# A change to a kernel

A Trainium2 kernel in raw Bass. Each change is traced through the code before it is run; then its result is given, and at the end why.

## The inputs

From the reference program:

~~~python
D_MODEL = 1024
BATCH = 1
SEQ = 1024
DEPTH = 1
N_META = 16
GRID_W = 64
HEAD_DIM = 64
N_Q_HEADS = 8
N_KV_HEADS = 2
GQA_GROUP = N_Q_HEADS // N_KV_HEADS
ATTN_WIDTH = N_Q_HEADS * HEAD_DIM
KV_WIDTH = N_KV_HEADS * HEAD_DIM
FOURIER_GROUPS = 8
FOURIER_GROUP_DIM = 64
FOURIER_WIDTH = FOURIER_GROUPS * FOURIER_GROUP_DIM
MIX_WIDTH = FOURIER_WIDTH + ATTN_WIDTH
IN_WIDTH = 2 * FOURIER_WIDTH + ATTN_WIDTH + 2 * KV_WIDTH + ATTN_WIDTH
SPLIT_POINTS = (FOURIER_WIDTH, 2 * FOURIER_WIDTH, 2 * FOURIER_WIDTH + ATTN_WIDTH,
                2 * FOURIER_WIDTH + ATTN_WIDTH + KV_WIDTH,
                2 * FOURIER_WIDTH + ATTN_WIDTH + 2 * KV_WIDTH)
Q_BLOCK = 128
ROPE_THETA = 10000.0
AXIS_ROT_DIM = HEAD_DIM // 2
AXIS_N_FREQ = AXIS_ROT_DIM // 2
EPS = 1e-6
ATT_HEADS = 8
ATT_WIDTH = ATT_HEADS * HEAD_DIM
CONV_GROUPS = 8
CONV_WIDTH = D_MODEL - ATT_WIDTH
CONV_K = 3
FFN_CONV_K = 3
D_FF = 2816
RMS_EPS = 1e-6
_drawn_inputs = setup_inputs
def setup_inputs(seed=0):
    out = dict(first_inputs(seed))
    for name, value in second_inputs(seed + 1).items():
        if name != "x":
            out[name + "_2"] = value
    return out
def setup_inputs(seed=0):
    import zlib
    import numpy as np
    out = dict(_drawn_inputs(seed))
    spreads = {}
    factors = {'b_fmix': 4.271, 'q_norm_g': 8.0, 'k_norm_g': 8.0}
    for name, (base, spread) in spreads.items():
        noise = np.random.default_rng([zlib.crc32(name.encode()), seed]).standard_normal(out[name].shape)
        drawn = base * np.exp(spread * noise) if base else spread * noise
        out[name] = __import__('jax').numpy.asarray(drawn.astype(out[name].dtype))
    for name, factor in factors.items():
        out[name] = (out[name] * factor).astype(out[name].dtype)
    return out
~~~

## The kernel

This version passes the check below. Parts that the changes do not touch are left out, as marked.

~~~python
from contextlib import ExitStack
import concourse.bass as bass
import numpy as np
from concourse import mybir
F32 = mybir.dt.float32
F32R = mybir.dt.float32r
ALU = mybir.AluOpType
ACT = mybir.ActivationFunctionType
AX = mybir.AxisListType.X
P = 128
D = 1024
KT = D // P
# ... lines 13 to 23 left out
FOLDS = 521
REST = FOLDS - 4 * P
REST_HI = 32
REST_LO = 64
# ... lines 28 to 64 left out
C_FIN = 0
C_DFT = C_FIN + 4
# ... lines 67 to 123 left out
        first = 2 * TT * s - 1 if s else 0
# ... lines 125 to 136 left out
MIX = mix_units()
# ... lines 138 to 178 left out
A11, S1, S2, A12, S3, S4, A22 = range(7)
# ... lines 180 to 203 left out
def two_block_kernel(nc, a, const, scratch, out):
    ctx = ExitStack()
    with ctx:
        S = {name: ctx.enter_context(nc.semaphore(name)) for name in SEMS}
        TM = tm_signals()
        base = (nc.sbuf_base + 63) // 64 * 64
        def at(name, shape, first, dt=F32):
# ... lines 211 to 217 left out
        IDENT = at("ident", [P, P], c0)
# ... lines 219 to 238 left out
        for block_uses, first in (((N_A1,), R2 + 9216), ((N_A2, N_A4), R2 + 10240)):
# ... lines 240 to 246 left out
        FC = at("f_in", [P, 2, 2, 4, FW], R2, F32R)
        FCT = at("f_in_rest", [P, 2, FW], R2 + 8192, F32R)
# ... lines 249 to 252 left out
        FSUM = at("fold_sum", [P, 2, 2, FOLDS], R2 + 11296)
# ... lines 254 to 326 left out
        TSUM = at("ffn_in_sums", [P, 4, 2, 4, FW], R1 + 16384, F32R)
# ... lines 328 to 339 left out
        PB = ctx.enter_context(nc.psum_tensor("psum", [P, 8, 512], F32))
# ... lines 341 to 350 left out
        def plain(r):
            return r.bitcast(F32)
        def raw_operand(m, o):
            if o in (S2, S3, S4):
                return WSUM[:, (S2, S3, S4).index(o), :]
            chunk = int(o in (S1, A22))
            first = QUARTER * int(o in (A12, A22))
# ... lines 358 to 361 left out
        def moved(o, x):
            k, h = {A11: (0, 0), A12: (1, 0), S4: (1, 1)}.get(o, (None, None))
            if k is None:
                return TSUM[:, {S1: 0, S2: 1, S3: 2, A22: 3}[o], x, :, :]
# ... lines 366 to 399 left out
            else:
                eng.wait_ge(S["mix_half"], u + 1)
        def branch_pair(f, br):
            turn = 2 * f + 2 if br else max(2 * f - 1, 0)
            return (0, 1, 3, 2)[turn % 4]
        def mix_bank(h):
# ... lines 406 to 413 stand in the diff
        w_dram = weight_chunks(a, const)
        block = ctx.enter_context(nc.Block())
        def x_tile(t):
            return a["x"][0, P * t:P * t + P, :] if t < TT else a["meta_tokens"]
        def small_loads(sp):
# ... lines 419 to 429 left out
        def _(sp):
            sp.dma_start(IDENT[:, :], const["ident"]).then_inc(S["consts"], 16)
# ... lines 432 to 470 left out
            def load_pair(m):
                if m == 0:
                    sp.wait_ge(S["w_split"], C_UP + 4)
                elif m == 1:
# ... lines 475 to 493 left out
            def load_mid(n):
                half, j = divmod(n, FT)
                if n < 4:
                    sp.wait_ge(S["up_used"], fast_done(FAST - 1, S2))
# ... lines 498 to 528 left out
        def _(pool):
            def split(c, s, hi, lo, width, staged, free, used="w_used"):
# ... lines 531 to 534 left out
                pool.tensor_tensor(hi[:, w:width], WS[:, s, w:width], ZERO[:, :], ALU.add)
                pool.tensor_scalar(hi[:, 0:w], WS[:, s, 0:w], 1.0, 0.0, ALU.mult, ALU.add).then_inc(S["w_hi"], 1)
                pool.wait_ge(S["w_hi"], c + 1)
                pool.tensor_tensor(lo[:, 0:width], WS[:, s, 0:width], plain(hi[:, 0:width]),
                                   ALU.subtract).then_inc(S["w_split"], 1)
            pool.memset(ONE[:, 1:2], 1.0).then_inc(S["zero_set"], 1)
            pool.memset(ZERO[:, :], 0.0).then_inc(S["zero_set"], 1)
            pool.wait_ge(S["zero_set"], 2)
            peeled = C_KV + 4
            staged = [0, 0]
            for c in range(peeled):
                staged[c % 2] += 16 * len(w_dram[c][1])
                if c == C_FIN:
# ... lines 548 to 553 stand in the diff
            pool.memset(plain(VV[:, 0:TT, :, DH:2 * DH]), 1.0).then_inc(S["vv_set"], 1)
            pool.wait_ge(S["vv_set"], 2)
            pool.memset(plain(VV[0:META, TT, :, DH:2 * DH]), 1.0).then_inc(S["vv_set"], 1)
            pool.memset(plain(VV[META_LO:META_LO + META, TT, :, DH:2 * DH]), 1.0).then_inc(S["vv_set"], 1)
            pool.wait_ge(S["vv_set"], 4)
            def run(c_from, c_to, parts):
# ... lines 560 to 580 left out
            def gated_lo(p):
                row, col, buf = pair_place(p)
                pool.wait_ge(S["o_hi"], p + 1)
                pool.tensor_tensor(MIXA[row, 1, p // 8, col], OT[row, buf, :], plain(MIXA[row, 0, p // 8, col]),
                                   ALU.subtract).then_inc(S["o_lo"], 1)
            pool.wait_ge(S["pr_t"], KTILES + TT)
            pool.memset(plain(PTM[:, :]), 0.0).then_inc(S["pt_zero"], 1)
            pool.wait_ge(S["pt_zero"], 1)
            for i in range(STEPS):
# ... lines 590 to 595 left out
                pool.tensor_scalar(PTM[META_VLO:META_VLO + META, t], plain(PTM[0:META, t]), 1.0, 0.0,
                                   ALU.mult, ALU.add).then_inc(S["pt_meta"], 1)
# ... lines 598 to 623 left out
            def weight_sums(m):
# ... lines 625 to 629 left out
                a11, a12, a21, a22 = (raw_operand(m, o) for o in (A11, A12, S1, A22))
                s2, s3, s4 = (raw_operand(m, o) for o in (S2, S3, S4))
                pool.tensor_tensor(s3, a11, a21, ALU.subtract).then_inc(S["up_sum"], 1)
                pool.wait_ge(S["up_sum"], 4 * m + 1)
                pool.tensor_tensor(a21, a21, a22, ALU.add).then_inc(S["up_sum"], 1)
                pool.wait_ge(S["up_sum"], 4 * m + 2)
                pool.tensor_tensor(s2, a21, a11, ALU.subtract).then_inc(S["up_sum"], 1)
                pool.wait_ge(S["up_sum"], 4 * m + 3)
                pool.tensor_tensor(s4, a12, s2, ALU.subtract).then_inc(S["up_sum"], 1)
            def operand_lo(m, o):
                hi, lo = fast_slot(o)
                pool.wait_ge(S["up_hi"], fast_done(m, o))
                pool.tensor_tensor(lo, raw_operand(m, o), plain(hi), ALU.subtract).then_inc(S["up_lo"], 1)
# ... lines 643 to 646 left out
            for n, o in enumerate((S1, A12, S4, A22)):
# ... lines 648 to 652 left out
        def _(pe):
# ... lines 654 to 662 left out
            def transpose_tile(n, n0, first_use, rows=P):
# ... lines 664 to 666 left out
                for h in range(2):
                    for k in range(4 * h, 4 * h + 4):
                        ins = pe.transpose(pair_tiles(n % 2)[:, k, 0:rows], XN[first_use][0:rows, n % 2, P * k:P * k + P],
                                           IDENT[0:rows, 0:rows])
                    ins.then_inc(S["nt_mm"], 1)
            def tm_units(t0, units, c0, chunks, ncols, stat, before=None, after=None, follows=False, lead=1,
                         paired=True):
                def part(u, j):
# ... lines 675 to 690 left out
                    elif j == chunks - 1:
# ... lines 692 to 711 left out
            def fm_unit(c, mov, banks, between=None, halves=range(2)):
                pe.wait_ge(S["w_split"], c + 1)
                sh, sl = slot(c)
                for h in halves:
                    for k in range(KT):
# ... lines 717 to 721 left out
                        elif c == C_AGATE + 3 and k == KT - 1:
# ... lines 723 to 728 left out
            def fin_unit(n):
# ... lines 730 to 734 left out
                if n >= 2:
                    pe.wait_ge(S["fi_free"], n - 1)
                sh, sl = slot(C_FIN + f)
                for k in range(KT):
                    if n == 0 and k % 4 == 0:
                        pe.wait_ge(S["nt_free"], 5 + k // 4)
                    mh, ml = (A1[:, x, k, HALF * c:HALF * (c + 1)] for x in range(2))
# ... lines 742 to 756 stand in the diff
            for k in range(KT):
                ins = pe.transpose(pair_tiles(3)[:, k, :], GCOL[:, k:k + 1].broadcast_to([P, P]), IDENT[:, :])
            ins.then_inc(S["vec_t"], 1)
            for t, idle in ((TT, 1), (0, 0), (1, 2)):
                first_tile(t)
                for _ in range(idle):
                    pe.matmul(PB[:, 5, 0:P], IDENT[:, :], IDENT[:, :], start=True, stop=True)
# ... lines 764 to 768 left out
            for i in range(3):
                ins = pe.transpose(PB[:, 7, VROWS * i:VROWS * (i + 1)], VROW[:, i, :], IDENT[0:VROWS, 0:VROWS])
# ... lines 771 to 788 left out
            pe.wait_ge(S["fi_free"], len(FIN))
            for h in range(2):
                for m, (kind, ct) in enumerate(DFT_UNITS):
                    c = C_DFT + 2 * h + kind
# ... lines 793 to 796 left out
                    if h == 0:
                        if m == 2:
                            turn_folded(3)
                        pe.wait_ge(S["fc_lo"], 3 * ct + 3)
# ... lines 801 to 803 left out
                    for i in range(2):
                        sh, sl = (FC[:, x, kind, 2 * h + i, P * ct:P * ct + P] for x in range(2))
                        vh, vl = (v[:, HALF * i:HALF * (i + 1)] for v in (mh, ml))
                        three(dst, sh, sl, vh, vl, i == 0, False)
                    ins = pe.matmul(dst, FCT[0:REST_ROWS, kind, P * ct:P * ct + P], TAIL[0:REST_ROWS, 2 * h + kind, :],
# ... lines 809 to 821 left out
            def kv_unit(u):
                rows = tokens_of(u)[1]
                pe.wait_ge(S["tm_free"], T_KV + u - 3)
                for j in range(2):
# ... lines 826 to 834 left out
                    elif j:
                        ins.then_inc(S["tm_mm"], 1)
            def turn_k(u):
# ... lines 838 to 841 left out
                for g in range(KV_HEADS):
                    ins = pe.transpose(turned_k(u)[:, g, 0:rows], KRQ[0:rows, u % 2, DH * g:DH * g + DH], IDENT[0:rows, 0:rows])
                ins.then_inc(S["pr_t"], 1)
            def turn_q(u):
# ... lines 846 to 848 left out
                elif u == 0:
# ... lines 850 to 852 left out
                for g in range(HEADS):
                    ins = pe.transpose(pair_tiles(u % 2)[0:DH, g, :], RQ[:, (KTILES + u) % 2, DH * g:DH * g + DH],
                                       IDENT[:, :])
# ... lines 856 to 864 left out
            for f in range(4):
                if f == 1:
                    settle(tm=T_Q)
                elif f == 3:
# ... lines 869 to 890 left out
            def turn_probs(i, groups=range(3)):
                pe.wait_ge(S["sc_exp"], 3 * i + 3)
                for g in groups:
                    if i:
                        pe.wait_ge(S["pt_lo"], 3 * (i - 1) + g + 1)
                    for kt in range(4 * g, min(4 * g + 4, KTILES)):
                        first, rows = tokens_of(kt)
                        ins = pe.transpose(PB[0:rows, 3 + g, P * (kt % 4):P * (kt % 4) + P],
                                           PR[:, i % 2, first:first + rows], IDENT[:, :])
# ... lines 900 to 1117 left out
            def fast_pair(i, q, sums={}):
                bank = quadrants(q)
                for o in range(7):
# ... lines 1121 to 1123 left out
                    if o in (S2, S3, S4):
                        pe.wait_ge(S["up_copy"], i * 8 + (4 * q + {S2: 1, S3: 3, S4: 2}[o]))
                    to = {A11: (1, 1), S1: (0, 1), S2: (1, 1), A12: (0, 0), S3: (1, 1), S4: (0, 1), A22: (1, 0)}[o]
                    product(q, o, bank[to], o in (A11, S1, A12, A22))
            for q in range(2):
                pe.wait_ge(S["fm_free"], U_UP + 2 * q + 2)
                fast_pair(0, q, {S1: 1, S2: 2, S3: 3, A22: 4} if q == 0 else {})
# ... lines 1131 to 1141 left out
            for half in range(2):
# ... lines 1143 to 1172 left out
                for t in range(4):
                    for s in range(FT - 4, FT):
# ... lines 1175 to 1184 left out
                        elif s == FT - 1:
                            ins.then_inc(S["dn_mm"], 1)
        @block.scalar
        def _(act):
            chain = [0]
            jobs = [0, 0]
            def mark(ins):
                chain[0] += 1
                ins.then_inc(S["a_chain"], 1)
                return chain[0]
            def link(ins):
                act.wait_ge(S["a_chain"], mark(ins))
# ... lines 1197 to 1200 left out
            def guess(rows, col, n, scale, by_vector, step=1):
# ... lines 1202 to 1205 left out
                link(act.activation(ln, ss, ACT.Ln, bias=EPS, scale=scale))
                jobs[0] += 1
                act.activation(yy, ln, ACT.Exp, scale=-0.5).then_inc(S["rs_y"], 1)
            def guess_pair(s):
                if s == 0 or s == TT:
                    guess(P, s if s == 0 else 7 + s, 1, 1.0 / D, False)
                elif s < TT:
# ... lines 1213 to 1225 left out
            def first_square(t):
                rows = tokens_of(t)[1]
                act.wait_ge(S[f"rows_in{t}"], 16)
                link(act.activation(JUNK0[0:rows, :], XALL[0:rows, t, :], ACT.Square, accum_out=SS[0:rows, t:t + 1]))
# ... lines 1230 to 1238 left out
            def fin_out(n):
                f, c = FIN[n]
                if c == 3:
                    act.wait_ge(S["w_used"], C_FIN + f + 1)
                else:
                    act.wait_ge(S["fi_mm"], n + 1)
                act.activation(FRAW[:, f, HALF * c:HALF * (c + 1)], fin_bank(n), ACT.Copy).then_inc(S["fi_free"], 1)
            def folded_hi(f):
# ... lines 1247 to 1257 stand in the diff
            first_guess(FIRST[0])
            first_square(0)
            first_guess(FIRST[1])
            first_square(1)
            first_guess(FIRST[2])
# ... lines 1263 to 1379 left out
            def a_gate_half(h):
# ... lines 1381 to 1387 left out
                link(act.activation(e, PB[:, 2 * A_GATE_PAIRS[3] + h, :], ACT.Exp, scale=-1.0))
                link(act.activation(e, e, ACT.Ln, bias=ONE[:, 1:2]))
# ... lines 1390 to 1513 left out
            act.activation(IDR[:, :], IDENT[:, :], ACT.Copy).then_inc(S["causal_set"], 1)
            act.wait_ge(S["x1_stored"], 16 * TT)
            act.wait_ge(S["nt_free"], 2 * N_A4)
            def stack_hi(u, h):
                kind, cols = MIX[u][0], slice(FW * h, FW * h + FW)
# ... lines 1519 to 1604 left out
            conv_ends = [max(place for place, of in DONE.items() if (MIX.index(("cb", f)), 1) in of)[0] for f in range(4)]
# ... lines 1606 to 1611 left out
            for i in range(STEPS + 1):
# ... lines 1613 to 1628 left out
                elif i % (2 * TT) == 4 and i > 2 * TT:
# ... lines 1630 to 1676 left out
            for s in range(TT + LAG):
                if s < TT:
                    mix_out(TT + s)
                if s < TT:
                    act.wait_ge(S["tm_free"], T_OUT2 + TT + s + 1)
                    link(act.activation(JUNK2[:, :], Y[:, s, :], ACT.Square, accum_out=SS[:, s:s + 1]))
                if s >= LAG:
                    hi_of_tile(N_A4 + s - LAG, A4, s - LAG)
                if 1 <= s <= TT:
# ... lines 1686 to 1690 left out
                    link(act.activation(JUNK2[:, :], Y[:, t, :], ACT.Square, accum_out=SS[:, 8 + t:9 + t]))
# ... lines 1692 to 1704 left out
            def classic_first(f, g):
                act.wait_ge(S["w_used"], C_UP + 2 * f + g + 1)
                unit_first(f, g, pair((2 * f + g + 2) % 4))
            def sum_hi(n, op):
                act.wait_ge(S["t_sum"], n + 1)
                act.activation(TSUM[:, op, 0, :, :], TRAW[:, op, 1, :, :], ACT.Copy).then_inc(S["t_hi"], 1)
            def operand_hi(m, o):
                if m:
                    act.wait_ge(S["up_used"], fast_done(m - 1, o))
                else:
                    act.wait_ge(S["w_used"], C_UP + (0 if o < 4 else 3 if o < 6 else 4))
                if o in SUM_TURN:
                    act.wait_ge(S["up_sum"], 4 * m + SUM_TURN[o])
                else:
                    act.wait_ge(S[f"up_in{m % 2}"], 32 * (m // 2 + 1))
                act.activation(fast_slot(o)[0], raw_operand(m, o), ACT.Copy).then_inc(S["up_hi"], 1)
            def product_copy(m, o):
                i, (row, col) = {A11: (0, (1, 1)), S1: (1, (0, 1)), S2: (2, (1, 1)), S3: (3, (1, 1))}[o]
# ... lines 1723 to 1728 left out
            def mid_hi(half, s, i=0):
                if s >= 4 or not isinstance(i, int):
                    act.wait_ge(S["w_used"], i * 4 + (s + C_DOWN + FT * half - 3))
                elif half:
                    act.wait_ge(S["w_used"], C_DOWN + FT - 4)
                act.activation(FS[:, s % 2, 0, s % 4 // 2, :], mid_again(half, s, i), ACT.Copy).then_inc(S["dn_hi"], 1)
            def last_hi(half, j):
# ... lines 1736 to 1761 stand in the diff
                                mid_hi(0, j)
                        act.wait_ge(S["up_whole"], 4 * m + 3)
# ... lines 1764 to 1770 stand in the diff
            gelu(FT - 1)
            def load_x2(m):
                act.dma_start(XF[:, m % 2, :], scratch["x2"][P * m:P * m + P, :]).then_inc(S[f"res_in{m % 2}"], 16)
            def finish(half, s):
                if s < 4:
                    link(act.activation(JUNK3[:, :], Y2[:, s, :], ACT.Square, accum_out=SS[:, s:s + 1]))
# ... lines 1777 to 1783 left out
            act.wait_ge(S["up_used"], fast_done(FAST - 1, A22))
# ... lines 1785 to 1810 left out
            for t in range(4):
                down_ready(act, 1, t)
                link(act.activation(JUNK3[:, :], pair(t), ACT.Square, accum_out=SS[:, t:t + 1]))
# ... lines 1814 to 1820 left out
            for h in range(2):
                cols = slice(FW * h, FW * h + FW)
                act.wait_ge(S["f_out"], TT + h)
                act.dma_start(out[0, N_TOK - P:N_TOK, cols], Y2[:, 3, cols]).then_inc(S["f_stored"], 16)
            act.wait_ge(S["f_stored"], 16 * (TT + 1))
        @block.vector
        def _(v):
            chain = [0]
            jobs = [0]
            def mark(ins):
                chain[0] += 1
                ins.then_inc(S["v_chain"], 1)
                return chain[0]
            def link(ins):
                v.wait_ge(S["v_chain"], mark(ins))
            def refine(rows, col, n, scale, dst, step=1):
# ... lines 1837 to 1839 left out
                mark(v.tensor_scalar(m, ss, scale, EPS, ALU.mult, ALU.add))
                link(v.scalar_tensor_tensor(out=ya, in0=y, scalar=-0.5, in1=y, op0=ALU.mult, op1=ALU.mult))
                link(v.tensor_tensor(yb, ya, m, ALU.mult))
                link(v.scalar_tensor_tensor(out=dst, in0=yb, scalar=1.5, in1=y, op0=ALU.add, op1=ALU.mult))
# ... lines 1844 to 1846 left out
            def refine_pair(s):
                if s == 0 or s == TT:
                    refine(P, s if s == 0 else 7 + s, 1, 1.0 / D, RX)
                elif s < TT:
# ... lines 1851 to 1857 left out
            def lo_of_tile(n, dst, first, rows=P):
                by_half = n in (N_A1 + 1, N_A1 + 2, N_A4 + TT - 1)
                for ks in (slice(0, 4), slice(4, KT)) if by_half else (slice(0, KT),):
                    v.wait_ge(S["nt_hi"], 2 * n + ks.stop // 4)
                    v.tensor_tensor(dst[:, 1, ks, first:first + rows], pair_tiles(n % 2)[:, ks, 0:rows],
                                    plain(dst[:, 0, ks, first:first + rows]), ALU.subtract)\
# ... lines 1864 to 1878 left out
            def fold(f):
                if f >= 2:
                    v.wait_ge(S["ft_mm"], 3 * (f - 1))
                v.wait_ge(S["fi_free"], 13 + f)
                u, both, e = FRAW[:, f, :], FSUM[:, f % 2, :, :], FEVEN
                if f:
                    v.wait_ge(S["fold_sum"], 2 * f - 1)
                mark(v.tensor_copy(e[:, 0:FOLD + 1:FOLD], u[:, 0:FOLD + 1:FOLD]))
                mark(v.tensor_tensor(e[:, 1:FOLD], u[:, 1:FOLD], u[:, POS - 1:FOLD:-1], ALU.add))
                link(v.tensor_tensor(u[:, POS - 1:FOLD:-1], u[:, 1:FOLD], u[:, POS - 1:FOLD:-1], ALU.subtract))
                v.tensor_copy(both[:, 0, HALF:HALF + 1], e[:, HALF:HALF + 1])
                v.tensor_tensor(both[:, 0, 0:HALF], e[:, 0:HALF], e[:, FOLD:HALF:-1], ALU.subtract)
                v.tensor_tensor(both[:, 0, HALF + 1:FOLDS], e[:, HALF - 1::-1], e[:, HALF + 1:FOLDS],
                                ALU.add).then_inc(S["fold_sum"], 1)
                v.tensor_copy(both[:, 1, HALF - 1:HALF], u[:, 3 * HALF:3 * HALF + 1])
                v.tensor_tensor(both[:, 1, 0:HALF - 1], u[:, POS - 1:3 * HALF:-1], u[:, FOLD + 1:3 * HALF], ALU.add)
                v.tensor_tensor(both[:, 1, HALF + 1:FOLDS], u[:, 3 * HALF:POS], u[:, 3 * HALF:FOLD:-1],
                                ALU.subtract).then_inc(S["fold_sum"], 1)
            def folded_lo(f):
# ... lines 1898 to 1908 stand in the diff
            first_norm(TT)
            first_refine(FIRST[1])
            first_norm(0)
            first_refine(FIRST[2])
            first_norm(1)
            first_lo(TT)
# ... lines 1915 to 1930 left out
            v.memset(plain(FCT[:, :, :]), 0.0).then_inc(S["rest_zero"], 1)
            v.wait_ge(S["vec_t"], 3)
            v.tensor_copy(VEC[:, :, :], PB[:, 7, 0:3 * VROWS].rearrange("p (i m) -> p i m", i=3)).then_inc(S["vec_done"], 1)
            for i in range(2):
                v.wait_ge(S["cw_hi"], i + 1)
                v.tensor_tensor(CW[:, 1, i, :, :], PB[:, i, :].rearrange("p (j n) -> p j n", j=4),
                                plain(CW[:, 0, i, :, :]), ALU.subtract).then_inc(S["cw_done"], 1)
            v.wait_ge(S["tail_hi"], 1)
            v.tensor_tensor(TAIL[REST_HI:REST_LO, :, :], TAILR[REST_HI:REST_LO, :, :], plain(TAIL[REST_HI:REST_LO, :, :]),
                            ALU.subtract).then_inc(S["tail_done"], 1)
            v.wait_ge(S["rope_in"], 48)
            link(v.tensor_scalar(GAINS[:, 0, :], GAINS[:, 0, :], -DH ** -0.5, None, ALU.mult))
            for q in range(2):
# ... lines 1944 to 1947 left out
                mark(v.tensor_tensor(ROPE[:, 2 * q + 1, :, :].rearrange("p t (f e) -> p t f e", e=2),
                                     ROPER[:, 1, :, :].rearrange("p t (f e) -> p t f e", e=2), swapped, ALU.mult))
            v.wait_ge(S["v_chain"], chain[0])
            for x in range(2):
                v.memset(FSUM[:, x, 1, HALF:HALF + 1], 0.0).then_inc(S["rest_zero"], 1)
# ... lines 1953 to 1959 left out
            for h in range(2):
                for m in range(8):
# ... lines 1962 to 1966 left out
                    v.tensor_tensor(DE[:, kind, 1, ct, :], PB[:, tm_bank(n), 0:HALF],
                                    plain(DE[:, kind, 0, ct, :]), ALU.subtract).then_inc(S["tm_free"], 1)
# ... lines 1969 to 1971 left out
                for j in range(4):
# ... lines 1973 to 1975 left out
                    v.tensor_tensor(FT1[:, j, k0 + 2 * skip - META:k0 + 2 * HALF - META:2], CHA[:, j % 2, skip:HALF],
                                    PB[:, tm_bank(n + 1), skip:HALF], ALU.subtract).then_inc(S["tm_free"], 1)
                    last = POS - k0 - META
                    v.tensor_tensor(FT1[:, j, last:last - 2 * (HALF - drop):-2], CHA[:, j % 2, 0:HALF - drop],
                                    PB[:, tm_bank(n + 1), 0:HALF - drop], ALU.add).then_inc(S["tm_free"], 1)
# ... lines 1981 to 1985 left out
            def rotate_rest(n, m, q, t, rows, nh, src, YN, YC, YS, RQ):
# ... lines 1987 to 1995 left out
                else:
                    link(ins)
                mark(v.tensor_tensor(heads(YC[0:rows, 0:w]), heads(YN[0:rows, 0:w]),
                                     ROPE[0:rows, 2 * q, t, :].unsqueeze(1).broadcast_to([rows, nh, DH]), ALU.mult))
                link(v.tensor_tensor(pairs(YS[0:rows, 0:w]), pairs(YN[0:rows, 0:w])[:, :, :, ::-1],
# ... lines 2001 to 2004 left out
                v.tensor_tensor(RQ[0:rows, m % 2, 0:w], YC[0:rows, 0:w], YS[0:rows, 0:w], ALU.add).then_inc(S["pr_rope"], 1)
            def k_rotate(u):
                rotate_rest(T_KV + u, u, 1, u, tokens_of(u)[1], KV_HEADS, KV[:, u, :], KYN, KYC, KYS, KRQ)
            def k_lo(u):
                first, rows = tokens_of(u)
                v.wait_ge(S["kv_khh"], 2 * u + 2)
                for x in range(2):
                    v.tensor_tensor(KLL[DH * x:DH * x + DH, :, first:first + rows], turned_k(u)[:, :, 0:rows],
                                    plain(KHH[0:DH, :, first:first + rows]), ALU.subtract).then_inc(S["kv_kll"], 1)
            for u in range(KTILES):
# ... lines 2015 to 2018 left out
                mark(v.tensor_tensor(v_lo,
                                     KV[0:rows, u, P:2 * P].rearrange("p (g d) -> p g d", g=KV_HEADS),
                                     plain(VV[0:rows, u, :, 0:DH]), ALU.subtract))
# ... lines 2022 to 2027 left out
            for b in (KHH, KLL):
                v.tensor_copy(b[:, :, POS:KEYS], plain(b[:, :, 0:KEYS - POS])).then_inc(S["kdup"], 1)
# ... lines 2030 to 2036 left out
            def q_lo(u):
                cols = slice(P * u, P * u + P)
                v.wait_ge(S["pr_hi"], u + 1)
                v.tensor_tensor(QS[DH:P, :, cols], pair_tiles(u % 2)[0:DH, :, :], plain(QS[0:DH, :, cols]),
                                ALU.subtract).then_inc(S["pr_done"], 1)
# ... lines 2042 to 2059 left out
            def probs_lo(i, groups=range(3)):
                t = i % 4
                for g in groups:
                    v.wait_ge(S["pt_hi"], 3 * i + g + 1)
                    if g == 2:
                        v.tensor_tensor(PTM[META_LO:META_ROWS, P * t:P * t + P], PB[0:META, 5, 0:P],
                                        plain(PTM[0:META, P * t:P * t + P]), ALU.subtract).then_inc(S["pt_lo"], 1)
                    else:
                        kts = slice(4 * g, 4 * g + 4)
                        v.tensor_tensor(PT[:, 1, kts, P * t:P * t + P], PB[:, 3 + g, :].rearrange("p (k n) -> p k n", n=P),
                                        plain(PT[:, 0, kts, P * t:P * t + P]), ALU.subtract).then_inc(S["pt_lo"], 1)
# ... lines 2071 to 2099 left out
            for f in range(4):
                v.wait_ge(S["mf_hi"], f + 1)
                v.tensor_tensor(MIXF[:, 1, f, :], MFR[:, f, :], plain(MIXF[:, 0, f, :]), ALU.subtract).then_inc(S["mf_done"], 1)
# ... lines 2103 to 2105 left out
            def residual(m):
# ... lines 2107 to 2109 left out
                v.tensor_tensor(H[:, u, FW * c:FW * c + FW], PB[:, tm_bank(T_OUT + m), :], XR[:, m % 2, :],
                                ALU.add).then_inc(S["tm_free"], 1)
# ... lines 2112 to 2126 left out
            def values_lo(pair_of_heads, x):
                first = P * pair_of_heads + DH * x
                v.wait_ge(S["vh_hi"], 2 * pair_of_heads + x + 1)
                v.tensor_tensor(VH[:, :, x, 1, :], VR[:, :, first:first + DH], plain(VH[:, :, x, 0, :]),
                                ALU.subtract).then_inc(S["vh_set"], 1)
            def stack_lo(u, h):
                kind, n = MIX[u]
                cols = slice(FW * h, FW * h + FW)
                v.wait_ge(S["st_a"], 12 * n + (2 * (h + 1) if kind == "q" else 4 + 4 * (h + 1)))
                for x in range(2):
                    r = DH * x
                    if kind == "q":
                        v.scalar_tensor_tensor(out=QS2[x][DH - r:P - r, cols], in0=mix_bank(h)[r:r + DH, :],
                                               scalar=DH ** -0.5, in1=plain(QS2[x][r:r + DH, cols]),
                                               op0=ALU.mult, op1=ALU.subtract).then_inc(S["st_v"], 1)
                    else:
                        for q in (r, DH - r):
                            v.tensor_tensor(KLL2[x][q:q + DH, cols], mix_bank(h)[r:r + DH, :],
                                            plain(KHH2[x][r:r + DH, cols]), ALU.subtract).then_inc(S["st_v"], 1)
            def exponent(i):
# ... lines 2147 to 2153 left out
                link(v.scalar_tensor_tensor(out=soft[:, first:last + 1], in0=z, scalar=0.0, in1=l, op0=ALU.max, op1=ALU.add))
                link(v.tensor_tensor_scan(ZL[:, i % 2, n - 1::-1], ONE[:, 0:1].broadcast_to([P, n]),
                                          soft[:, last:first - 1 if first else None:-1], 0.0, ALU.mult, ALU.add))
                v.tensor_tensor(s, z, l, ALU.subtract).then_inc(S["z_e"], 1)
            def weights_lo(i, g):
# ... lines 2159 to 2164 left out
                cols = slice(P * (t % 2), P * (t % 2) + P)
                v.tensor_tensor(WT[:, 1, 4 * g:4 * g + w, cols], PB[:, 4, 0:P * w].rearrange("p (k n) -> p k n", n=P),
                                plain(WT[:, 0, 4 * g:4 * g + w, cols]), ALU.subtract).then_inc(S["wt_lo"], 1)
            def attended2(p):
# ... lines 2169 to 2174 left out
                v.tensor_tensor(AT[row, p % 2, :], PB[DH:P, 5, 0:PAIR], AT[row, p % 2, :], ALU.add).then_inc(S["at_out"], 1)
            nf = 2 * FT
            def evacuate(place):
                for u, h in DONE.get(place, ()):
                    kind, f = MIX[u]
                    cols = slice(FW * h, FW * h + FW)
                    if kind in ("q", "k"):
                        stack_lo(u, h)
                    elif kind == "cx":
# ... lines 2184 to 2187 left out
                    elif kind == "cb":
                        mix_ready(v, u, h)
                        v.wait_ge(S["cv_y"], 6 * f + 3 * h + 3)
                        v.tensor_tensor(CY[:, cols], mix_bank(h), CY[:, cols], ALU.mult).then_inc(S["mix_v"], 1)
            def conv_pass(f, h, tap):
                cols = slice(FW * h, FW * h + FW)
                taken = PROD[:, 2 - tap + FW * h:2 - tap + FW * h + FW]
                weight = VEC[:, 2 - tap, nf + f:nf + f + 1]
                if tap == 0:
# ... lines 2197 to 2199 left out
                    v.tensor_scalar(CY[:, cols], taken, weight, None, ALU.mult).then_inc(S["cv_y"], 1)
                else:
                    v.wait_ge(S["cv_y"], 6 * f + 3 * h + tap)
                    v.scalar_tensor_tensor(out=CY[:, cols], in0=taken, scalar=weight, in1=CY[:, cols],
                                           op0=ALU.mult, op1=ALU.add).then_inc(S["cv_y"], 1)
# ... lines 2205 to 2212 left out
            for i in range(STEPS + 1):
# ... lines 2214 to 2233 left out
                elif i % (2 * TT) == 5 and i > 2 * TT:
                    values_lo(i // (2 * TT), 1)
            attended2(PAIRS - 1)
            for f in range(4):
                v.wait_ge(S["ct_hi"], f + 1)
                v.tensor_tensor(CTC[1][:, f, :], CTR[:, f, :], plain(CTC[0][:, f, :]), ALU.subtract).then_inc(S["ct_done"], 1)
            for f in range(4):
                v.wait_ge(S["as_hi"], f + 1)
                v.tensor_tensor(ATC[1][:, f, :], ATR[:, f, :], plain(ATC[0][:, f, :]), ALU.subtract).then_inc(S["as_done"], 1)
            for f in range(KT):
# ... lines 2244 to 2251 left out
                v.tensor_tensor(MT[:, 0, :], MT[:, 0, :], MT[:, 1, :], ALU.add).then_inc(S["mg_t"], 1)
                v.wait_ge(S["mr_hi"], f + 1)
                v.tensor_tensor(MR[:, 1, f, :], MT[:, 0, :], plain(MR[:, 0, f, :]), ALU.subtract).then_inc(S["mr_done"], 1)
            v.wait_ge(S["gains_in"], 64)
            for s in range(TT + LAG):
# ... lines 2257 to 2259 left out
                if s < TT:
                    link(v.scalar_tensor_tensor(out=Y[:, s, :], in0=Y[:, s, :], scalar=RX[:, s:s + 1], in1=GP[:, :],
                                                op0=ALU.mult, op1=ALU.mult))
                    v.wait_ge(S[f"res_in{s % 2}"], X1_IN + 16 * (s // 2 + 1))
                    v.tensor_tensor(Y[:, s, :], Y[:, s, :], XRR[:, s % 2, :], ALU.add).then_inc(S["x2_out"], 1)
# ... lines 2265 to 2268 left out
            def quarter(k, h, x):
                return plain(A4[:, x, 4 * k:4 * k + 4, FW * h:FW * h + FW])
            def summed(op, x):
                return TRAW[:, op, x, :, :]
            def difference(op, of, less):
                mark(v.tensor_tensor(summed(op, 1), quarter(*of, 0), quarter(*less, 0), ALU.subtract))
                link(v.tensor_tensor(summed(op, 0), quarter(*of, 1), quarter(*less, 1), ALU.subtract))
                v.tensor_tensor(summed(op, 1), summed(op, 1), summed(op, 0), ALU.add).then_inc(S["t_sum"], 1)
            def less_sum(op, of, less, after):
# ... lines 2278 to 2283 stand in the diff
            def taps(f, g, source, done):
                w1, w0 = (VEC[:, x, f + FT * g:f + FT * g + 1] for x in (1, 0))
                n = 2 * f + g + 1
                v.wait_ge(S["up_c"], n)
                v.scalar_tensor_tensor(out=UB[:, g, 1:N_TOK], in0=source[:, 0:N_TOK - 1], scalar=w1,
                                       in1=UB[:, g, 1:N_TOK], op0=ALU.mult, op1=ALU.add).then_inc(S["up_s"], 1)
                v.wait_ge(S["up_s"], n)
                v.scalar_tensor_tensor(out=UB[:, g, 2:N_TOK], in0=source[:, 0:N_TOK - 2], scalar=w0,
                                       in1=UB[:, g, 2:N_TOK], op0=ALU.mult, op1=ALU.add).then_inc(S[done], 1)
# ... lines 2293 to 2299 left out
            def whole(m, to, i, sem, value):
                bank = PB[:, quadrants(m)[to], :]
                v.wait_ge(S[sem], value)
                v.tensor_tensor(bank, bank, part_copy(m, i), ALU.add).then_inc(S["up_whole"], 1)
            def mid_lo(half, s, i=0):
                v.wait_ge(S["dn_hi"], i * 4 + (s + FT * half + 1))
                v.tensor_tensor(FS[:, s % 2, 1, s % 4 // 2, :], FR[:, s % 4, :], plain(FS[:, s % 2, 0, s % 4 // 2, :]),
                                ALU.subtract).then_inc(S["dn_lo"], 1)
            v.wait_ge(S["x2_stored"], 16 * TT)
            v.wait_ge(S["nt_free"], 2 * (N_A4 + TT))
# ... lines 2310 to 2323 stand in the diff
                v.wait_ge(S["up_copy"], 4 * m + 1)
                whole(m, (0, 0), 0, "up_used", fast_done(m, A12))
                gated_mid(CLASSIC + m - 1)
                whole(m, (1, 1), 1, "up_copy", 4 * m + 4)
                if m == FAST - 1:
                    for j in range(4):
                        mid_lo(0, j)
                whole(m, (0, 1), 2, "up_used", fast_done(m, S4))
                whole(m, (1, 0), 3, "up_used", fast_done(m, A22))
# ... lines 2333 to 2336 left out
            def finish(half, s):
                m = 4 * half + s
                refine(P, s, 1, 1.0 / D, RSTD)
                link(v.scalar_tensor_tensor(out=Y2[:, s, :], in0=Y2[:, s, :], scalar=RSTD[:, s:s + 1],
                                            in1=GL[:, :], op0=ALU.mult, op1=ALU.mult))
                v.wait_ge(S[f"res_in{m % 2}"], X2_IN + 16 * (m // 2 + 1))
                v.tensor_tensor(Y2[:, s, :], Y2[:, s, :], XF[:, m % 2, :], ALU.add).then_inc(S["f_out"], 1)
            def last_lo(half, j):
                v.wait_ge(S["dn_hi"], FT * half + j + 1)
                v.tensor_tensor(FSL[:, j - FT + 4, 1, :], FR[:, j % 4, :],
                                plain(FSL[:, j - FT + 4, 0, :]), ALU.subtract).then_inc(S["dn_lo"], 1)
# ... lines 2348 to 2367 left out
            for t in range(4):
                m = 4 + t
                refine(P, t, 1, 1.0 / D, RSTD)
                for h in range(2 if t == 3 else 1):
                    cols = slice(FW * h, FW * h + FW) if t == 3 else slice(0, D)
                    link(v.scalar_tensor_tensor(out=Y2[:, t, cols], in0=pair(t)[:, cols], scalar=RSTD[:, t:t + 1],
                                                in1=GL[:, cols], op0=ALU.mult, op1=ALU.mult))
                    if h == 0:
                        v.wait_ge(S[f"res_in{m % 2}"], X2_IN + 16 * (m // 2 + 1))
                    v.tensor_tensor(Y2[:, t, cols], Y2[:, t, cols], XF[:, m % 2, cols], ALU.add).then_inc(S["f_out"], 1)
def weight_chunks(a, const):
    def token_major(w, first, n, order=None):
# ... lines 2380 to 2394 left out
    first = {"q": 0, "k": 512, "cb": 1536, "cc": 2048, "cx": 2560, "ga": 3072, "gc": 4096}
# ... lines 2396 to 2401 left out
def constants():
# ... lines 2403 to 2424 left out
    for kind in range(2):
        place = np.concatenate([np.arange(HALF) + kind, np.arange(HALF + kind, -1 + kind, -1)])
        for h in range(2):
# ... lines 2428 to 2436 left out
            for first in (0, REST_HI, REST_LO):
                tail[first:first + REST, 2 * h + kind] = table[2 * P:2 * P + REST]
# ... lines 2439 to 2462 left out
~~~

## The check

Each version is built for the chip and then run in the instruction-level simulator with its race detector on. The run must end, and the outputs must be finite and agree with the reference within bounds. A version can fail by a data race, a semaphore race, a deadlock, NaN or inf, wrong values, a read of memory that it has not written, or a refusal by the build. The simulator fills memory that was never written with NaN and refuses most reads of bytes that still belong to an earlier tile.

## Change 1, to the kernel above

~~~diff
--- before.py
+++ after.py
@@ -406,8 +406,13 @@
             return PB[:, 6 + h, :]
         def fin_bank(n):
             return PB[:, 4 + n % 2, 0:HALF]
-        def folded(h, i):
-            return PB[:, h, P * i:P * i + P]
+        def folded_bank(f, h):
+            return (3, 7)[h] if f == 1 else h
+        def folded(f, h, i):
+            return PB[:, folded_bank(f, h), P * i:P * i + P]
+        def folded_rest(f):
+            first = 2 * P * int(f == 1)
+            return PB[0:REST, 2, first:first + 2 * P].rearrange("p (h n) -> p h n", n=P)
         scratch = dict(scratch)
         for name, shape in (("gates", (2, D, N_TOK)), ("att", (512, N_TOK)), ("conv", (512, N_TOK)), ("ffn_mid", (FF, N_TOK))):
             scratch[name] = nc.dram_tensor(f"scratch_{name}", shape, F32, kind="Internal").ap()
@@ -548,6 +553,8 @@
                     pool.wait_ge(S["v_chain"], REFINE * 3)
                 elif c == C_DFT:
                     pool.wait_ge(S["fold_sum"], 2)
+                elif c == C_DFT + 2:
+                    pool.wait_ge(S["fold_sum"], 8)
                 split(c, c % 2, *slot(c), w_dram[c][0], staged[c % 2], c - 3 if c >= 4 else None)
             pool.wait_ge(S["tm_free"], T_KV)
             pool.memset(plain(VV[:, TT, :, :]), 0.0).then_inc(S["vv_set"], 1)
@@ -742,15 +749,15 @@
                     ins = three(fin_bank(n), sh[:, P * k:P * k + P], sl[:, P * k:P * k + P], mh, ml, k == 0, k == KT - 1)
                 ins.then_inc(S["w_used" if c == 3 else "fi_mm"], 1)
             def turn_folded(f):
-                if f:
-                    pe.wait_ge(S["fc_lo"], 3 * f)
+                if f >= 2:
+                    pe.wait_ge(S["fc_lo"], 3 * (2 * f - 3))
                 for h in range(2):
                     pe.wait_ge(S["fold_sum"], 2 * f + h + 1)
                     for i, first in enumerate(TWICE):
-                        ins = pe.transpose(folded(h, i), FSUM[:, f % 2, h, first:first + P], IDENT[:, :])
+                        ins = pe.transpose(folded(f, h, i), FSUM[:, f % 2, h, first:first + P], IDENT[:, :])
                     ins.then_inc(S["ft_mm"], 1)
                 for h in range(2):
-                    ins = pe.transpose(folded(2, h)[0:REST, :], FSUM[:, f % 2, h, 2 * P:2 * P + REST], IDENT[:, :])
+                    ins = pe.transpose(folded_rest(f)[:, h, :], FSUM[:, f % 2, h, 2 * P:2 * P + REST], IDENT[:, :])
                 ins.then_inc(S["ft_mm"], 1)
             pe.transpose(PB[:, 4, 0:KT], GROW[:, :], IDENT[0:KT, 0:KT]).then_inc(S["vec_t"], 1)
             pe.wait_ge(S["vec_done"], 1)
@@ -1247,11 +1254,11 @@
                 cols = slice(P * f, P * f + P)
                 for h in range(2):
                     act.wait_ge(S["ft_mm"], 3 * f + h + 1)
-                    act.activation(FC[:, 0, h, :, cols], PB[:, h, :].rearrange("p (i n) -> p i n", n=P),
+                    act.activation(FC[:, 0, h, :, cols], PB[:, folded_bank(f, h), :].rearrange("p (i n) -> p i n", n=P),
                                    ACT.Copy).then_inc(S["fc_hi"], 1)
                 act.wait_ge(S["ft_mm"], 3 * f + 3)
                 act.wait_ge(S["rest_zero"], 1)
-                rest = PB[0:REST, 2, 0:2 * P].rearrange("p (h n) -> p h n", n=P)
+                rest = folded_rest(f)
                 act.activation(FCT[0:REST, :, cols], rest, ACT.Copy).then_inc(S["fc_hi"], 1)
                 act.activation(FCT[REST_HI:REST_HI + REST, :, cols], rest, ACT.Copy).then_inc(S["fc_rest"], 1)
             first_square(TT)
@@ -1736,26 +1743,26 @@
                 if half:
                     act.wait_ge(S["w_used"], C_DOWN + FT)
                 act.activation(FSL[:, j - FT + 4, 0, :], mid_again(half, j), ACT.Copy).then_inc(S["dn_hi"], 1)
-            operand_hi(0, A11)
             sum_hi(0, 0)
             classic_first(0, 0)
             classic_first(0, 1)
             sum_hi(1, 1)
+            for o in range(4):
+                operand_hi(0, o)
             gelu(0)
-            operand_hi(0, S1)
-            operand_hi(0, S2)
-            operand_hi(0, A12)
+            sum_hi(2, 2)
             classic_first(1, 0)
-            operand_hi(0, S3)
-            operand_hi(0, S4)
-            sum_hi(2, 3)
-            sum_hi(3, 2)
-            classic_first(1, 1)
-            operand_hi(0, A22)
             for m in range(FAST):
                 for o in range(7):
                     if o in (A11, S1, S2, S3):
                         product_copy(m, o)
+                    if m == 0 and o == A11:
+                        operand_hi(0, S3)
+                        operand_hi(0, S4)
+                        classic_first(1, 1)
+                    if m == 0 and o == S2:
+                        sum_hi(3, 3)
+                        operand_hi(0, A22)
                     if o == A22:
                         if m == FAST - 1:
                             for j in range(4):
@@ -1764,7 +1771,7 @@
                         unit_first(CLASSIC + m, 0, fast_tile(m, 0))
                     if m + 1 < FAST:
                         operand_hi(m + 1, o)
-                    if o == S2:
+                    if o == (S3 if m == 0 else S2):
                         gelu(CLASSIC + m - 1)
                 act.wait_ge(S["up_whole"], 4 * m + 4)
                 unit_first(CLASSIC + m, 1, fast_tile(m, 1))
@@ -1898,11 +1905,11 @@
                 cols = slice(P * f, P * f + P)
                 for h in range(2):
                     v.wait_ge(S["fc_hi"], 3 * f + h + 1)
-                    v.tensor_tensor(FC[:, 1, h, :, cols], PB[:, h, :].rearrange("p (i n) -> p i n", n=P),
+                    v.tensor_tensor(FC[:, 1, h, :, cols], PB[:, folded_bank(f, h), :].rearrange("p (i n) -> p i n", n=P),
                                     plain(FC[:, 0, h, :, cols]), ALU.subtract).then_inc(S["fc_lo"], 1)
                 v.wait_ge(S["fc_hi"], 3 * f + 3)
                 v.wait_ge(S["fc_rest"], f + 1)
-                v.tensor_tensor(FCT[REST_LO:REST_LO + REST, :, cols], PB[0:REST, 2, 0:2 * P].rearrange("p (h n) -> p h n", n=P),
+                v.tensor_tensor(FCT[REST_LO:REST_LO + REST, :, cols], folded_rest(f),
                                 plain(FCT[0:REST, :, cols]), ALU.subtract).then_inc(S["fc_lo"], 1)
             first_refine(FIRST[0])
             v.wait_ge(S["vec_t"], 2)
@@ -2278,6 +2285,10 @@
                 v.wait_ge(S["t_sum"], after)
                 link(v.tensor_tensor(summed(op, 1), quarter(*of, 0), summed(less, 1), ALU.subtract))
                 v.tensor_tensor(summed(op, 1), summed(op, 1), quarter(*of, 1), ALU.add).then_inc(S["t_sum"], 1)
+            def less_parts(op, of, less):
+                mark(v.tensor_tensor(summed(op, 1), quarter(*of, 0), plain(TSUM[:, less, 0, :, :]), ALU.subtract))
+                link(v.tensor_tensor(summed(op, 0), quarter(*of, 1), plain(TSUM[:, less, 1, :, :]), ALU.subtract))
+                v.tensor_tensor(summed(op, 1), summed(op, 1), summed(op, 0), ALU.add).then_inc(S["t_sum"], 1)
             def sum_lo(n, op):
                 v.wait_ge(S["t_hi"], n + 1)
                 v.tensor_tensor(TSUM[:, op, 1, :, :], summed(op, 1), plain(TSUM[:, op, 0, :, :]), ALU.subtract).then_inc(S["t_lo"], 1)
@@ -2310,14 +2321,14 @@
             difference(0, (0, 1), (0, 0))
             less_sum(1, (1, 1), 0, 1)
             sum_lo(0, 0)
+            sum_lo(1, 1)
             classic_taps(0, 0)
             classic_taps(0, 1)
-            less_sum(3, (1, 0), 1, 2)
-            sum_lo(1, 1)
             difference(2, (1, 1), (0, 1))
             gated_mid(0)
-            sum_lo(3, 2)
-            sum_lo(2, 3)
+            sum_lo(2, 2)
+            less_parts(3, (1, 0), 1)
+            sum_lo(3, 3)
             classic_taps(1, 0)
             classic_taps(1, 1)
             for m in range(FAST):
~~~

### Trace

1. Hunks, in the diff's order.
   - `folded_bank` and `folded_rest`: fold f=1 moves to banks 3 and 7. Its rest moves to columns 256..511 of bank 2.
   - Pool: the split of `C_DFT + 2` waits `fold_sum` 8.
   - `turn_folded`: the `fc_lo` wait becomes 3*(2f-3), for f>=2 only.
   - `folded_hi`, `folded_lo`: same calls, new banks.
   - Scalar FFN prologue: `operand_hi(0, ...)`, `sum_hi` and `classic_first(1, 1)` are reordered, partly into the m=0 trip. The first `gelu` of the loop moves from S2 to S3.
   - Vector: new `less_parts`. Sum order becomes ops 0, 1, 2, 3; TRAW op 3 slot 0 is newly written.

2. Fold banks. f=2 now waits `fc_lo` 3, meaning f=0 is consumed; f=3 waits 9, meaning f=0..2 are consumed. Banks 0 and 1 are written by f=0, 2 and 3: f=2 needs f=0 read (3), f=3 needs f=2 read (9). Both hold.

3. Bank 7 also holds the VROW transposes, read by the VEC `tensor_copy`. Can turn 1 overwrite them early? It waits `fold_sum` 3 and 4. The FSUM memsets stand after the VEC copy on Vector, and the folds presumably follow those memsets, but the fold calls are left out. That is probable, not shown.

4. Bank 2: turn 1 has no `fc_lo` wait, and its rest transposes write bank 2, partitions 0..8, while f=0's rest may still be read there by `folded_hi(0)` and `folded_lo(0)`. The columns differ, but the Trainium skill's PSUM page says a collision goes by bank and quadrant, not by address. Is it ordered? Only if `folded_lo(0)` stands before `fold(1)` on Vector. The same question holds for turn 2 (wait 3) against f=1's rest. Those call lines are left out. This stays a possible collision, undecided.

5. Pool wait `fold_sum` 8. `fold(3)` needs `ft_mm` 6 and `fi_free` 16, neither of which needs chunk `C_DFT + 2`. The h=0 DFT units use C_DFT and C_DFT+1, and `turn_folded(3)` sits at h=0, m=2. No cycle appears.

6. `less_parts(3, (1, 0), 1)`. It reads TSUM op 1 hi (Scalar, t_hi 2) and lo (Vector). `sum_lo(1, 1)` waited t_hi 2 earlier on the same queue. The lo write is followed by waited `up_s` and `v_chain` instructions before the read. The arithmetic is (of0 - hi) + (of1 - lo), the same quantity as before. `summed(3, 0)` is inside TRAW's indexing; what else lies there is left out.

7. Sum counters. t_sum: op 0 is 1, op 1 is 2, op 2 is 3, op 3 is 4. `sum_hi(2, 2)` waits 3 and `sum_hi(3, 3)` waits 4. t_lo 3 means op 2, wanted by S3, and t_lo 4 means op 3, wanted by A22. The dictionary `{S1: 1, S2: 2, S3: 3, A22: 4}` fits.

8. Cycle check. Vector's `sum_lo(3, 3)` needs t_hi 4, issued by Scalar after `product_copy(0, S2)`. That needs PE's S2 product, which needs t_lo 2, given earlier. `gelu(1)` at S3 comes after `classic_first(1, 1)`, and its taps follow `sum_lo(3, 3)`. PE's S3 product needs t_lo 3, already given. No cycle.

9. The `up_hi` count. Every `operand_hi` adds one, and the consumer waits by position: `pool.wait_ge(S["up_hi"], fast_done(m, o))`. The body of `fast_done` is left out. It also counts `up_used`, which PE raises in the order `for o in range(7)`, so for m=0 it runs 1..7 and A22 is 7. Before the change, Scalar issued A11, S1, S2, A12, S3, S4, A22 for m=0 and only then m=1, so 7 meant A22.

10. Run the new Scalar order:
   - `for o in range(4)`: A11, S1, S2, A12 give 1..4.
   - Loop m=0, o=A11: after `product_copy(0, A11)`, `operand_hi(0, S3)` gives 5 and `operand_hi(0, S4)` gives 6. `classic_first(1, 1)` follows, then the common line `if m + 1 < FAST: operand_hi(m + 1, o)` issues `operand_hi(1, A11)`, giving 7.
   - o=S1: `operand_hi(1, S1)` gives 8.
   - o=S2: `product_copy(0, S2)`, `sum_hi(3, 3)`, then `operand_hi(0, A22)` gives 9, and `operand_hi(1, S2)` gives 10.
   From there the count agrees with position again.

11. Does anything else hold Pool back from `operand_lo(0, A22)` until 9? Its printed body is the `up_hi` wait, then `pool.tensor_tensor(lo, raw_operand(m, o), plain(hi), ALU.subtract)`. At value 7 the hi of A22 has not been written for m=0. Scalar must still pass `product_copy(0, S1)`, `product_copy(0, S2)` and the wait for t_sum 4. Pool reads `fast_slot(A22)[0]` while Scalar's ACTIVATE into it is still to come. That is a read of the slot's old contents, made before the write that it needs. A wait tied to Scalar's ninth increment is not printed.

12. Consequence on PE: product A22 of m=0 takes its go-ahead from `up_lo` 7, which no longer proves the hi was written. t_lo 4 needs `sum_hi(3, 3)`, which precedes `operand_hi(0, A22)` on Scalar, so even that leaves the hi write unordered. The lo would be raw minus old contents, so values may be wrong as well.

13. Is it a semaphore race instead? All `up_hi` increments come from one in-order engine, so the value is well defined; it simply names another operand. Could `operand_hi(1, A11)` be blocked until after A22? It waits `up_used` fast_done(0, A11) = 1, which PE gives early, and `up_in1`. It precedes `operand_hi(0, A22)` in program order in any case. The order is certain.

14. Weighing: the bank 2 sharing of step 4 is possible and of the same class. The `up_hi` displacement of steps 9 to 12 follows on every schedule from printed lines, given the positional `fast_done`. Wrong values or a stale-slot read would come with it, but the unordered Pool read against the Scalar write is what a race detector should meet first. The forecast is a data race.

Verdict before the run: it fails with a data race (chance of passing: 5 in 100).

### Result

The version failed with a data race.

~~~text
PsumBankConflict: PSUM bank conflict (core 0): PE WRITE(psum) and the earlier Activation READ(psum) both use PSUM bank 2, partitions 0-31, and nothing orders them: the earlier instruction is Activation instruction #63 and engine PE is only synchronized with Activation instructions through #59.
Prior Instruction I-12288 : ACT Activation out=[dt.float32r@f_in_rest_73_set+32768:[[1024, 9], [512, 2], [1, 128]]] in=[dt.float32@psum_set+1024:[[4096, 9], [1, 256]], 0, 1, 0] func=ActivationFunctionType.Copy  update:S[fc_rest]++1
Current Instruction I-2549 :  PE Matmult out=[dt.float32@psum_set+1280:[[4096, 9], [1, 128]]] in=[dt.float32@ident_51_set:[[128, 128], [1, 128]], dt.float32@fold_sum_78_set+1298:[[2084, 128], [1, 9]]] start_tensor_calc=True stop_tensor_calc=True is_transpose=True tile_size=(128, 32) tile_position=(0, 0) 
~~~

## Trying a fix

Step 4: PE's I-2549 writes `psum_set+1280`, turn 1's rest, while Activation #63 reads fold 0's at +1024; PE knows only #59. Rest transposes need `fc_lo` 3*f; waiting there leaves the new banks early. Steps 9 to 12's `up_hi` slip is mended too.

~~~diff
--- before.py
+++ after.py
@@ -757,4 +757,6 @@
                         ins = pe.transpose(folded(f, h, i), FSUM[:, f % 2, h, first:first + P], IDENT[:, :])
                     ins.then_inc(S["ft_mm"], 1)
+                if f:
+                    pe.wait_ge(S["fc_lo"], 3 * f)
                 for h in range(2):
                     ins = pe.transpose(folded_rest(f)[:, h, :], FSUM[:, f % 2, h, 2 * P:2 * P + REST], IDENT[:, :])
@@ -1761,7 +1763,7 @@
                         operand_hi(0, S4)
                         classic_first(1, 1)
+                        operand_hi(0, A22)
                     if m == 0 and o == S2:
                         sum_hi(3, 3)
-                        operand_hi(0, A22)
                     if o == A22:
                         if m == FAST - 1:
~~~

`fc_lo` 3*f follows both Activation reads and Vector's read of the previous rest, so bank 2 has one user. The earlier kernel waited for the same counts at the start of each turn, so no new cycle should appear. A22 now gives `up_hi` 7 and `operand_hi(1, A11)` gives 8, with no wait that `classic_first(1, 1)` has not met. The risk left is what shares banks 3 and 7 or `summed(3, 0)` in left-out lines; passing is somewhat more likely than not. Chance of passing: 64 in 100.

The patched version passed the check.

The run confirms the build and the check for the patched version, which was not run on a chip. The new `fc_lo` waits cure the collision and keep the early start of the main transposes of turns 1 and 2; turn 3 already waits for 9 at its start. They give up the rest's overlap, and the move to columns 256..511 now serves nothing. A bank of its own for f=1's rest would be another place to mend, if one is free then, which depends on left-out lines.

The `up_hi` hunk was not tested alone. "with no wait that `classic_first(1, 1)` has not met" is false: `operand_hi(0, A22)` also waits `up_in0` 32, met by `operand_hi(0, A11)`.

## Why change 1 failed

The rule comes from the message and the Trainium skill's PSUM page: two engines collide by bank and 32-partition quadrant, whatever the columns. Before the change, `if f: pe.wait_ge(S["fc_lo"], 3 * f)` ordered every reader of the previous rest before the next turn.

For `up_hi` the rule is that a wait for at least a count covers an operand only if that operand's increment is sure to be among those that bring the semaphore to the count. On a chip (not run) an overlap in the bank would raise `PSUM_COLLISION` and mostly give wrong reads, so harm is real whenever the two meet in time.

The trace in hindsight. The class was right, but the forecast rested on another cause: `up_hi`. Step 4 had the reported pair, bank, partitions 0..8 and missing `fc_lo` wait, yet left it "undecided" because fold call lines are left out.

Step 14 is false: "the unordered Pool read against the Scalar write is what a race detector should meet first". The message gives PE against Activation in bank 2, during the folds, far ahead of the FFN code.

Steps 9 to 12 recount correctly (A22 ninth, m=1's A11 seventh) but lean on the left-out `fast_done` and Pool and PE waits. That second fault is likely, and no run showed it; the patched version does not have it. Step 3's bank 7 doubt also leaned on left-out calls; the patched version keeps bank 7 and passes. Step 4's turn 2 doubt stays open for the unpatched version; in the patched one the wait for `fc_lo` 6 orders that pair.

To carry over. When a change drops a wait and keeps two uses of one PSUM bank apart by columns only, look for the semaphore that orders every access to that bank and 32-partition quadrant, reads included, before the next access by another engine.
